# A change to a kernel

A Trainium2 kernel in raw Bass. Each change is traced through the code before it is run; then its result is given, and at the end why.

## The inputs

From the reference program:

~~~python
D_MODEL = 1024
BATCH = 1
SEQ = 512
DEPTH = 1
CHUNK = 64
POOL_WIDTH = D_MODEL // 2
POOL_GROUPS = 4
POOL_GROUP_DIM = POOL_WIDTH // POOL_GROUPS
POOL_WINDOWS = (2, 4, 8, 16)
CONV_WIDTH = D_MODEL // 2
CONV_K = 31
D_FF = 4 * D_MODEL
IN_COLS = POOL_WIDTH + 2 * CONV_WIDTH + 2 * D_MODEL
EPS = 1e-6
NSA_HEADS = 8
NSA_KV_GROUPS = 2
NSA_HPG = NSA_HEADS // NSA_KV_GROUPS
NSA_HEAD_DIM = 64
N_NSA_BRANCH = 3
CMP_LEN = 32
CMP_STRIDE = 16
CMP_HIDDEN = 128
SLC_LEN = 64
SLC_TOPK = 16
WINDOW = 512
Q_BLOCK = 128
FORCE_SCORE = 1.0e4
GLA_HEADS = 4
GLA_DK = 64
GLA_DV = 128
GLA_GATE_RANK = 16
GLA_GATE_TAU = 16.0
GLA_CHUNK = 64
ROPE_THETA = 500000.0
ROPE_DIM = NSA_HEAD_DIM // 4
D_FF_2 = (8 * D_MODEL + 3 * 256 - 1) // (3 * 256) * 256
NEG_INF = -1e30
NSA_Q_COLS = NSA_HEADS * NSA_HEAD_DIM
NSA_KV_COLS = N_NSA_BRANCH * 2 * NSA_KV_GROUPS * NSA_HEAD_DIM
NSA_GATE_COLS = NSA_HEADS * N_NSA_BRANCH
GLA_QK_COLS = GLA_HEADS * GLA_DK
GLA_V_COLS = GLA_HEADS * GLA_DV
def setup_inputs(seed=0):
    out = dict(first_inputs(seed))
    for name, value in second_inputs(seed + 1).items():
        if name != "x":
            out[name + "_2"] = value
    return out
def setup_inputs(seed=0):
    import zlib
    import numpy as np
    out = dict(_drawn_inputs(seed))
    spreads = {}
    factors = {'conv_b': 2.851,
     'conv_ln_b': 5.95,
     'norm_mix_2': 6.48,
     'cmp_pe_k_2': 8.0,
     'cmp_pe_v_2': 38.038,
     'cmp_k_w1_2': 3.97,
     'cmp_k_w2_2': 4.038,
     'gla_gate_b_2': 5.708,
     'gla_norm_2': 8.0,
     'norm_ffn_2': 17.057}
    for name, (base, spread) in spreads.items():
        noise = np.random.default_rng([zlib.crc32(name.encode()), seed]).standard_normal(out[name].shape)
        drawn = base * np.exp(spread * noise) if base else spread * noise
        out[name] = jnp.asarray(drawn.astype(out[name].dtype))
    for name, factor in factors.items():
        out[name] = (out[name] * factor).astype(out[name].dtype)
    return out
~~~

## The kernel

This version passes the check below. Parts that the changes do not touch are left out, as marked.

~~~python
import itertools
import numpy as np
import concourse.bass as bass
from concourse import mybir
from contextlib import ExitStack
P = 128
T = 512
D = 1024
KT = D // P
TT = T // P
POOL_G = 4
CONV_K = 31
# ... lines 13 to 40 left out
    def wait(self, eng, back=0):
        eng.wait_ge(self.sem, self.n - back + self.extra)
# ... lines 43 to 77 left out
def build(nc, a, out):
# ... lines 79 to 109 left out
    GT = at("gate_tanh", [2 * KT, T], f32, R1)
# ... lines 111 to 148 left out
    G = [nc.alloc_psum_tensor(f"gemm{i}", [P, T], f32) for i in range(4)]
    M = [nc.alloc_psum_tensor(f"misc{i}", [P, T], f32) for i in range(4)]
    ctx = ExitStack()
    sems = {}
    def S(name):
        if name not in sems:
            sems[name] = ctx.enter_context(nc.semaphore(name))
        return sems[name]
    raw_ready = [S(f"raw_ready{i}") for i in range(RING)]
    evac = [S(f"evacuated{i}") for i in range(4)]
# ... lines 159 to 197 left out
    def evac_at(m, i=0, per=0):
        return evac[m % 4], m // 4 + 2 + i * (per // 4)
# ... lines 200 to 279 left out
    OBHI, OBLO = at("ob_hi", [4, T], f32r, R1 + 40), at("ob_lo", [4, T], f32r, R1 + 48)
    WINDOWS_DONE = (0 + 1 + 2 + 3) + (N_UP - FIRST7) + 3 + 16
    ZP = at("cmp_windows", [2, 16, 2 * 32], f32, R1 + 48)
    PES = at("cmp_positions_swapped", [2, 16], f32, R1 + 58)
    VBD = at("v_cmp_blocks", [2, 4 * HD], f32, R1 + 82)
    W2 = [at(f"cmp_w2_{i}", [HD], f32, CB + 6 + 0.25 * i) for i in range(2)]
    HT, HX = at("cmp_tanh", [P], f32, R1 + 64.5), at("cmp_hidden", [P], f32, R1 + 65)
    HXT, KC = at("cmp_hidden_T", [4, 32], f32, R1 + 65.5), at("k_cmp", [32], f32, R1 + 60)
    PC, PCT = at("p_cmp", [TT, HEADS, 32], f32, SB), [at(f"p_cmp_T{p}", [TT, P], f32, (R1 + 84, SB + 12)[p]) for p in range(2)]
    PB = [at(f"probs{i}", [2, T], f32, SB + 4 * i) for i in range(2)]
    PT_PAIR = at("probs_T", [2, T], f32, SB + 8)
    PT = [PT_PAIR[:, i, :] for i in range(2)]
    MXC, SMC, FC = (at(n, [TT * HEADS], f32, R1 + 86 + 0.125 * j) for j, n in enumerate(("cmp_max", "cmp_sum", "cmp_factor")))
    NG = [at(f"neg_max{i}", [2], f32, R1 + 86.625 + 0.0625 * i) for i in range(2)]
    SUM = [at(f"row_sum{i}", [2], f32, R1 + 86.75 + 0.0625 * i) for i in range(2)]
    FS = [at(f"o_factor{i}", [2], f32, R1 + 86.5 + 0.0625 * i) for i in range(2)]
    OAHI, OALO = at("oa_hi", [4, T], f32r, R1 + 66), at("oa_lo", [4, T], f32r, R1 + 56)
    AHI, ALO = at("ffn_in_hi", [8, 4, T // 2], f32r, R1), at("ffn_in_lo", [8, 4, T // 2], f32r, R1 + 32)
    ASUM = at("ffn_in_sums", [4, 4, T // 2], f32, R1 + 48)
    FRAW = [at(f"ffn_raw{i}", [KT, SLAB], f32, kb) for i, kb in enumerate((R1 + 64, 48, 64))]
    FLO_ = [at(f"ffn_lo{i}", [KT, SLAB], f32r, kb) for i, kb in enumerate((R1 + 64, 48, 64))]
    FHI_ = [at(f"ffn_hi{i}", [KT, SLAB], f32r, kb) for i, kb in enumerate((56, 72))]
    FSUM = [at(f"ffn_sums{i}", [3, 4, P], f32, kb) for i, kb in enumerate((R1 + 72, 80))]
    FSUML = [at(f"ffn_sums_lo{i}", [3, 4, P], f32r, kb) for i, kb in enumerate((R1 + 72, 80))]
    FSUMH = [at(f"ffn_sums_hi{i}", [3, 4, P], f32r, kb) for i, kb in enumerate((R1 + 78, 88))]
    XGN, FUP = at("x_gained_pair", [2, T], f32, R1 + 72), at("ffn_up", [2, T], f32, R1 + 84)
    FGATE = at("ffn_gate", [2, T], f32, SB + 4)
    JP1, JU2, JU3, JU4 = (at(n, [T // 2], f32, kb) for n, kb in (("copy_p1", 86), ("join_u2", 87), ("join_u3", 94), ("join_u4", 95)))
    ACTH, ACTL = at("ffn_act_hi", [KT, T], f32r, 16), at("ffn_act_lo", [KT, T], f32r, 32)
    OTK = at("out_tokens", [TT, D], f32, R1)
    XG = at("x_gained", [KT, T], f32, R1 + 16)
    ROOT_TOK, RSTD_TOK = at("out_root", [TT], f32, SB + 12), at("out_rstd", [TT], f32, SB + 12.5)
    SQE = at("end_squares", [2, T], f32, R1 + 82)
    END, HALF = PH["fdown_end"][2], T // 2
    GE = [G[(END + q) % 4] for q in range(4)]
    OUT_BANKS = [M[0], M[1], M[2], GE[0], GE[1], M[0], M[1], M[2]]
    OUT_AT = [1, 2, 3, 4, 5, 7, 6, 8]
# ... lines 317 to 329 stand in the diff
    SIDE = [slice(0, HALF), slice(HALF, T)]
    FFN_ROOT, FFN_RSTD = 5, 3
    SF, N_W = PH["fgate0"][0], 11
    W_SLAB = [PH[f"fgate{w}"][0] - SF for w in range(N_W)]
    SEVENS = [W_SLAB[w] + n for w in range(1, N_W) for n in range(2) if w + n != 2 or n == 0]
    GATE_N, UP_N = [[SEVENS.index(W_SLAB[w] + n) for w in range(2, N_W)] for n in range(2)]
    GATE_N, UP_N = [None, 0] + GATE_N, [None, None] + UP_N
    JOINS_TO = [sum(7 if x in UP_N else 8 for x in range(n)) for n in range(len(SEVENS))]
    SEVEN_OF = {f_: n for n, f_ in enumerate(SEVENS)}
    SPLIT_AT = [SF + sum(3 if x in SEVEN_OF else 1 for x in range(f_)) for f_ in range(N_SLABS - SF + 1)]
    TILE_HI_AT, SUMS_HI_AT = (5, 6, 7, 8, 10, 11, 13, 14), (9, 12, 15, 16)
    UP7 = N_UP - FIRST7
    PRODUCTS_0, JOINED_0, COPIED_0, SUMMED_0, PARTS_0, GAINED_0 = 7 * UP7, UP_JOINS * UP7, UP7, 3 * UP7, 4, KT
    PART_OF = {1: 1, 7: 1, 5: 2, 6: 2, 4: 2, 2: 3, 3: 3}
    LEFT_OF = {1: 0, 2: 2, 4: 3, 5: 4, 6: 5, 7: 6, 3: 7}
    ORDER = (1, 6, 7, 5, 2, 4, 3)
    U2_AT, U3_AT, U4_AT, C22_AT, C11_AT, C21_AT, C12_AT, SCALED_AT = range(1, 9)
    def done_at(n, p):
        return 7 * n + ORDER.index(p) + 1
    def joined_at(n, x):
        return S("joined"), JOINED_0 + JOINS_TO[n] + x
    def p_bank(n, p):
        return M[(done_at(n, p) - 1) % 4]
    def p_read(n, p):
        return (S("copied"), COPIED_0 + n + 1) if p == 1 else joined_at(n, {6: U2_AT, 7: U3_AT, 5: C22_AT, 2: C11_AT, 4: C21_AT, 3: C12_AT}[p])
    def sums_of(n):
        return FSUM[(n + 1) % 2], FSUMH[(n + 1) % 2], FSUML[(n + 1) % 2]
    def slab_done(f_):
        return (S("products"), PRODUCTS_0 + 7 * (SEVEN_OF[f_] + 1)) if f_ in SEVEN_OF else (S("block_full"), BLOCKS_BEFORE[SF + f_ + 1])
    ffn_raw_ready = [S("up_raw_ready1"), raw_ready[0], raw_ready[1]]
    def ffn_raw_full(f_):
        n = f_ % 3
        before = ring_pieces(n - 1, SF - 1) if n else 32 * (1 + len(range(1, N_ML, 3)))
        if n == 1:
            before += 32 * len(range(2, N_ML, 3))
        return ffn_raw_ready[f_ % 3], before + 32 * (f_ // 3 + 1)
    def upper(t, k):
# ... lines 367 to 369 left out
    def _(sp):
        for t in range(TT):
            sp.dma_start(XTOK[:, t, :], a["x"][0, t * P:(t + 1) * P, :]).then_inc(S(f"x_loaded{t}"), 16)
        def load(s, pieces):
# ... lines 374 to 382 left out
            if in_mlp(s):
# ... lines 384 to 388 left out
                elif s == ML + 1:
                    sp.wait_ge(S("block_full"), PH["conv_out"][2])
                elif s == ML + 2:
# ... lines 392 to 399 left out
            elif s in PREV:
# ... lines 401 to 436 left out
        for name, n, _ in MLP_PHASES:
            for j in range(n):
# ... lines 439 to 446 left out
                elif name[0:4] == "down":
                    kt = 4 * int(name[4:])
                    load(s, [(wide(raw_of(s))[:, k:k + 2, :], w_down[:, kt + k:kt + k + 2, 2 * SLAB * j:2 * SLAB * (j + 1)]) for k in (0, 2)])
# ... lines 450 to 461 left out
        for j, q in enumerate((2, 3, 0, 1)):
            if j == 3:
                mk = BLOCKS_BEFORE[PH["nsa"][0]]
                sp.wait_ge(S("gpsimd_prepared"), 5)
                for k in (2, 4, 6, 7, 8, 9):
                    sp.wait_ge(*evac_at(mk + k))
# ... lines 468 to 482 left out
        def ffn_load(f_, pieces):
            if f_ == 0:
                sp.wait_ge(S("block_full"), BLOCKS_BEFORE[PH["wout"][0]])
            elif f_ == 1:
                sp.wait_ge(S("lo_done"), PH["wout"][0] + 4)
            elif f_ == 2:
# ... lines 489 to 514 left out
    def _(pe):
        def gemm(s, m, kts, col0, hi, lo, ready=None):
            pe.wait_ge(evac[m % 4], m // 4 + 1)
            bank, first = G[m % 4], True
            for n, kt in enumerate(kts):
                if ready:
                    ready(n)
                for w, x in ((hi_of, hi), (hi_of, lo), (lo_of, hi)):
                    last = n == len(kts) - 1 and w is lo_of
                    mm = nc.tensor.matmul(bank[:], w(s)[:, kt, col0:col0 + P], x(n), start=first, stop=last)
# ... lines 525 to 745 left out
        def up_product(u, p):
# ... lines 747 to 753 left out
            for pair in range(4):
                (ah, al), (bh, bl) = left(p, pair), up_right(u, p, pair)
                for n, (w, x) in enumerate(((bh, ah), (bh, al), (bl, ah))):
# ... lines 757 to 778 left out
                if j == 0 and n % 3 == 0:
                    pe.wait_ge(S("hlo_ready"), f_base + 3 * KT + k + 1)
                mm = nc.tensor.matmul(G[m % 4][:], w(s)[:, k, P * b:P * b + P], x(3 * KT + k), start=n == 0, stop=n == 23)
            if last == 24:
                mm.then_inc(S("block_full"), 1)
        slab(PH["up2"][0], h(HHI), h(HLO))
        for j in range(2):
            mlp_down(0, j)
        slab(PH["up3"][0], h(HHI), h(HLO))
        for u in range(FIRST7, N_UP):
            for p in UP_ORDER:
                if u == FIRST7 and p == 6:
                    pe.wait_ge(S("ffn_sums_split"), 4)
                up_product(u, p)
            if f"down{u // 2 - 1}" in PH and u % 2 == 0:
                for j in range(2):
                    mlp_down(u // 2 - 1, j)
        for first, last in ((0, 18), (18, 24)):
            for b in range(2):
                end_block_part(0, b, first, last)
        for j in (1, 2):
            for b in range(2):
                end_block_part(j, b, 0, 24)
        pe.wait_ge(S("lo_done"), PH["down_end"][0] + 4)
        down_end(0, 0, 24)
        down_end(1, 0, 24)
        down_end(2, 0, 6)
        pe.wait_ge(S("sq_added"), 2 * KT)
        half_mean(0, SQA[:], True, False)
        pe.wait_ge(S("ysq_ready"), KT)
        half_mean(0, SQ[1][:], False, True).then_inc(S("left_mean"), 1)
        down_end(2, 6, 24)
        pe.wait_ge(S("left_inverted"), 2)
        half_spread(0, M[1])
        down_end(3, 0, 24)
        misc = [Count(x) for x in read]
        def take(b):
# ... lines 816 to 822 stand in the diff
            s = s0 + j
            slab(s, h(HHI), h(HLO))
        def first_in():
            blocks = [(s0, 0, m0), (s0 + 1, 0, m0 + 1), (s0 + 1, P, m0 + 2)]
            pe.wait_ge(S("lo_done"), s0 + 2)
            for _, _, m in blocks:
                pe.wait_ge(evac[m % 4], m // 4 + 1)
            for half in range(2):
                for k in range(KT):
                    if half:
                        pe.wait_ge(S("u_hi_ready"), k + 1)
                    else:
                        pe.wait_ge(S("hi_left"), KT + k + 1)
                    for s, c0, m in blocks:
                        for w in (hi_of,) if s == s0 else (hi_of, lo_of):
                            nc.tensor.matmul(G[m % 4][:, SIDE[half]], w(s)[:, k, c0:c0 + P], UHI[:, k, SIDE[half]],
                                             start=half == 0 and k == 0 and w is hi_of, stop=False)
                    if half == 0 and k == 3:
                        half_mean(1, SQA[:], True, False)
                        pe.wait_ge(S("right_squared"), 1)
                        half_mean(1, SQ[0][:], False, False)
                        pe.wait_ge(S("right_squared"), 2)
                        half_mean(1, SQ[1][:], False, True).then_inc(S("mean_ready"), 1)
                    if half == 0 and k == 5:
                        pe.wait_ge(S("rows_inverted"), 3)
                        pe.wait_ge(S("right_read"), 3)
                        half_spread(1, M[2])
            for k in range(KT):
                pe.wait_ge(S("u_lo_ready"), k + 1)
                for s, c0, m in blocks:
                    mm = nc.tensor.matmul(G[m % 4][:], hi_of(s)[:, k, c0:c0 + P], ULO[:, k, :], start=False, stop=k == KT - 1)
                    if k == KT - 1:
                        mm.then_inc(S("block_full"), 1)
        first_in()
        for k in range(KT):
            pe.wait_ge(S("x1_squared"), KT + k + 1)
            mm = mean_rows(Y[:, k, :], k == 0, k == KT - 1)
# ... lines 860 to 862 left out
        pe.wait_ge(*evac_at(m0))
# ... lines 864 to 877 left out
        def v_head(hd):
            pe.wait_ge(*evac_at(BLOCKS_BEFORE[s0 + 3] + hd))
# ... lines 880 to 911 left out
        def v_branch(i):
            pe.wait_ge(*evac_at(BLOCKS_BEFORE[s0 + 7] + 3 + 2 * i))
# ... lines 914 to 916 left out
        for k in range(8):
            if k in (4, 6):
                half(7 + k // 2, 0, lambda: v_branch(k // 2 - 2), 4)
            elif k < LEVELS:
# ... lines 921 to 928 left out
        misc[0].wait(pe)
        misc[1].wait(pe)
# ... lines 931 to 939 left out
        misc[2].wait(pe)
        misc[3].wait(pe)
# ... lines 942 to 967 left out
        pe.wait_ge(*evac_at(BLOCKS_BEFORE[s0 + 11] + 1))
# ... lines 969 to 988 left out
        misc[2].wait(pe)
        nc.tensor.transpose(take(3)[:, 0:P], HX[:], IDENT[:]).then_inc(S("hidden_T"), 1)
        gate_part(6, 0, 8)
        misc[3].wait(pe)
# ... lines 993 to 996 left out
        bank = take(1)
        for g in range(2):
            mm = nc.tensor.matmul(bank[0:32, 64 * g:64 * g + 64], HXT[:, 2 + g, :], W2[1][:], start=True, stop=True)
        mm.then_inc(S("cmp_full"), 1)
        gate_part(6, 8, 12)
        misc[0].wait(pe)
        pe.wait_ge(S("masks_ready"), 1)
        banks = take(2), take(3)
        for g in range(2):
            nc.tensor.matmul(banks[g][:].rearrange("p (t h n) -> p t h n", h=4, n=32), IDENTB[:],
                             CMPMB[:].unsqueeze(2).broadcast_to([P, TT, 4, 32]), start=True, stop=False)
        for t in range(TT):
            for q in range(4):
                o = P * t + 32 * q
                for g in range(2):
                    mm = nc.tensor.matmul(banks[g][:, o:o + N_CMP], QR[64 * g:64 * g + 64, q, t * P:(t + 1) * P],
                                          KC[64 * g:64 * g + 64, 0:N_CMP], start=False, stop=t == TT - 1 and q == 3)
                    if t == TT - 1 and q == 3:
                        mm.then_inc(S("cmp_scores"), 1)
        gate_part(6, 12, 24)
        gate_block(7)
        pe.wait_ge(S("cmp_scaled"), 2)
        for t in range(TT):
            bank = take(t // 2) if t % 2 == 0 else bank
            for g in range(2):
                mm = nc.tensor.transpose(bank[:, (2 * (t % 2) + g) * P:(2 * (t % 2) + g + 1) * P],
                                         PC[:].rearrange("p t h n -> p t (h n)")[:, t, P * g:P * (g + 1)], IDENT[:])
            mm.then_inc(S("probs_T_full"), 1)
        sM, _, mM, _ = PH["merge_a"]
        def gate_matmuls(first, last):
            for x in range(first, last):
                bl, kt, n = x // 24, x % 24 // 3, x % 3
                m, s = mM + bl, sM + bl // 2
                if x % 48 == 0:
                    pe.wait_ge(S("lo_done"), s + 1)
                if x % 24 == 0:
                    if bl < 2:
# ... lines 1034 to 1043 stand in the diff
        def scores(step):
            t, i, q = step // 8, step % 8 // 4, step % 4
            banks, w = SCORE[step % 2], t * P
            if step >= 2:
                pe.wait_ge(S("exp_done"), 2 * step - 2)
            for g in range(2):
                rows = slice(64 * g, 64 * g + 64)
                nc.tensor.matmul(banks[g][:, 0:w + P], QT[rows, q, w:w + P], KR[rows, i, 0:w + P],
                                 start=True, stop=True).then_inc(S("scores_full"), 1)
        def transpose_probs(step, g):
            t, q = step // 8, step % 4
            pe.wait_ge(S("probs_scaled"), 2 * step + g + 1)
            bank = take(PT_BANK[step][g])
            for kb in range(t + 1):
                mm = nc.tensor.transpose(bank[:, kb * P:(kb + 1) * P], PB[q % 2][:, g, kb * P:(kb + 1) * P], IDENT[:])
            mm.then_inc(S("probs_T_full"), 1)
        def transpose_both(step):
            t, q = step // 8, step % 4
            pe.wait_ge(S("probs_scaled"), 2 * step + 2)
            bank = take(PT_BANK[step][0])
            for g in range(2):
                for kb in range(t + 1):
                    mm = nc.tensor.transpose(bank[:, g * HALF + kb * P:g * HALF + (kb + 1) * P], PB[q % 2][:, g, kb * P:(kb + 1) * P], IDENT[:])
                mm.then_inc(S("probs_T_full"), 1)
        def cmp_values(t):
            if t:
                pe.wait_ge(S("oa_lo_ready"), t)
            else:
                take(3)
            for q in range(4):
                for g in range(2):
                    nc.tensor.matmul(M[3][HD * g:HD * g + HD, q * P:(q + 1) * P], VBD[:, g, HD * q:HD * q + HD],
# ... lines 1076 to 1083 stand in the diff
                                          PT[g][:, kb * P:(kb + 1) * P], start=False, stop=step % 8 == 7 and kb == t)
            mm.then_inc(S("pv_done"), 1)
        pe.wait_ge(S("ropes_ready"), 6)
        gate_matmuls(0, GATE_AHEAD)
        misc[0].wait(pe)
        misc[1].wait(pe)
        scores(0)
        for b in range(mM - 4, mM):
            if b % 4 >= 2:
                pe.wait_ge(*evac_at(b))
        scores(1)
        gate_matmuls(GATE_AHEAD, GATE_DONE[0])
        for step in range(STEPS):
            if step < 16:
# ... lines 1098 to 1106 stand in the diff
                cmp_values(step // 8)
            values(step)
        gate_matmuls(GATE_DONE[STEPS], 8 * 24)
        pe.wait_ge(S("oa_lo_ready"), TT)
        s0, _, b0, _ = PH["branch2"]
        for j in range(4):
            pe.wait_ge(S("lo_done"), s0 + j + 1)
            for b in range(4):
                if j == 0 and b in (1, 2):
                    pe.wait_ge(*evac_at(mM + 5 + b))
                hi, lo = ((OAHI, OALO), (OBHI, OBLO))[b % 2]
                gemm(s0 + j, b0 + 4 * j + b, range(4 * (b % 2), 4 * (b % 2) + 4), P * (b // 2), h(hi), h(lo))
        run("wout", h(HHI), h(HLO), ready=h_ready(H2 + KT))
        fbase = H2 + 2 * KT
        def right_of(t, tsum, p, pair):
            if p in (5, 6, 4):
                return tsum[:, (5, 6, 4).index(p), pair, :]
            c0 = P * (p in (7, 3))
            return t[:, 2 * pair + (p in (2, 3)), c0:c0 + P]
        def product(n, p):
            f_, (_, sums_hi, sums_lo) = SEVENS[n], sums_of(n)
            pe.wait_ge(S("lo_done"), SPLIT_AT[f_] + PART_OF[p])
            earlier = done_at(n, p) - 5
            if earlier >= 0:
                pe.wait_ge(*p_read(earlier // 7, ORDER[earlier % 7]))
            bank, a_ = p_bank(n, p), LEFT_OF[p]
            for pair in range(4):
                hi = right_of(FHI_[f_ % 2], sums_hi, p, pair)
                lo = right_of(FLO_[f_ % 3], sums_lo, p, pair)
                for i, (w_, x) in enumerate(((hi, AHI), (hi, ALO), (lo, AHI))):
                    mm = nc.tensor.matmul(bank[:, 0:HALF], w_, x[:, a_, pair, :], start=pair == 0 and i == 0,
                                          stop=pair == 3 and i == 2)
            mm.then_inc(S("products"), 1)
        def up_block(w, b, between=lambda k: None):
            f_, m = W_SLAB[w] + 1, PH[f"fup{w}"][2] + b
            if b == 0:
                pe.wait_ge(S("lo_done"), SPLIT_AT[f_] + 1)
# ... lines 1144 to 1246 left out
        pe.wait_ge(*evac_at(END))
        pe.wait_ge(*evac_at(END + 1))
# ... lines 1249 to 1255 left out
        pe.wait_ge(*evac_at(END + 2))
# ... lines 1257 to 1272 left out
    def _(act):
        act.dma_start(SETUP[:], a["setup"].rearrange("p (n c) -> p n c", c=P)).then_inc(S("setup_loaded"), 16)
        root = Count(S("root_ready"))
        def mlp_hi_space(s):
            if s == ML:
                act.wait_ge(S("block_full"), BLOCKS_BEFORE[PH["up2"][0]])
            elif s == ML + 1:
# ... lines 1280 to 1282 left out
        def split_hi(s):
            if s < N_SLABS:
# ... lines 1285 to 1287 left out
                elif s in HI_AFTER:
# ... lines 1289 to 1291 left out
                elif s in PREV:
# ... lines 1293 to 1335 left out
        def merge_gate(j, m, i):
            full(m, i, 4)
            nc.scalar.activation(GT[:, j + (m - j - 12) + 4 * i, :], G[m % 4][:], ACT.Tanh, scale=0.5).then_inc(evac[m % 4], 1)
        for c in range(CC):
# ... lines 1340 to 1343 left out
            if c >= 2:
                act.wait_ge(*evac_at(m - 5))
            nc.scalar.activation(SG[c % 2][:], G[m % 4][:], ACT.Tanh, scale=0.5).then_inc(evac[m % 4], 1)
        for j in range(2):
            split_hi(CC + j + 1)
            for b in range(2):
# ... lines 1350 to 1353 left out
                elif g == 0:
# ... lines 1355 to 1357 left out
        def last_gates(s):
            for m in (2 * s, 2 * s + 1):
                full(m)
                nc.scalar.activation(GT[:, m - 12, :], G[m % 4][:], ACT.Tanh, scale=0.5).then_inc(evac[m % 4], 1)
# ... lines 1362 to 1372 left out
        nc.scalar.activation(GT[:, 14, :], G[2][:], ACT.Tanh, scale=0.5).then_inc(evac[2], 1)
# ... lines 1374 to 1379 left out
        nc.scalar.activation(GT[:, 15, :], G[3][:], ACT.Tanh, scale=0.5).then_inc(evac[3], 1)
# ... lines 1381 to 1384 left out
        for c in range(CC):
# ... lines 1386 to 1388 left out
            nc.scalar.activation(SQ[c % 2][:], CV[:, c, :], ACT.Tanh, scale=0.5).then_inc(S("ln_tanh"), 1)
# ... lines 1390 to 1449 left out
        def up_square(t):
            if t < 2 * FIRST7:
                act.wait_ge(*evac_at(PH[f"up{t // 2}"][2] + t % 2))
# ... lines 1453 to 1490 left out
        def last_square(base):
            def evacuate(j, m, i):
                act.wait_ge(*evac_at(m, i, 4))
# ... lines 1494 to 1502 left out
        for k in range(KT):
# ... lines 1504 to 1509 left out
            elif k % 2 == 0:
# ... lines 1511 to 1546 left out
        for k in range(KT):
# ... lines 1548 to 1558 left out
            act.wait_ge(*evac_at(b0 + k))
# ... lines 1560 to 1591 left out
        A_, same = nc.scalar.activation, Count(S("scalar_step"))
# ... lines 1593 to 1603 left out
        A_(GTH[:], M[1][:, 0:TT * 32].rearrange("p (t n) -> p t n", n=32)[:, :, 0:24], ACT.Tanh, scale=0.5).then_inc(read[1], 1)
        split(4)
        for j in range(2):
            act.wait_ge(read[2 + j], 1)
# ... lines 1608 to 1615 left out
        act.wait_ge(*evac_at(m0 + 3))
        act.wait_ge(*evac_at(m0 + 4))
# ... lines 1618 to 1620 left out
        def v_out(hd):
            act.wait_ge(S("v_T"), hd + 1)
            A_(VG[:, :, hd, :], M[hd][:].rearrange("p (c d) -> p c d", d=P), ACT.Copy).then_inc(read[hd], 1)
# ... lines 1624 to 1628 left out
        def r_out(hd):
            full(m0 + 9 + hd)
            A_(RG[:, hd, :], G[(m0 + 9 + hd) % 4][:], ACT.Tanh, scale=0.5).then_inc(S("branch_tanh"), 1)
# ... lines 1632 to 1652 left out
        for k in range(7):
            for i in range(2):
                if k == 4 + 2 * i:
                    act.wait_ge(S("vb_T"), i + 1)
                    A_(VT[:, i, :, :], M[0][:].rearrange("p (c d) -> p c d", d=P), ACT.Copy).then_inc(read[0], 1)
# ... lines 1658 to 1662 left out
            elif k == LEVELS - 2:
# ... lines 1664 to 1676 left out
        def gate_out(x):
            m = BLOCKS_BEFORE[s0 + 12] + x
            copy_out(m, GT[:, KT + (x + 4) % KT, :], ACT.Tanh, scale=0.5)
        q_out(7)
        split(12)
        for j in range(2):
            act.wait_ge(S("k_T"), j + 1)
            A_(KTOK[:, :, j * P:(j + 1) * P], M[j][:].rearrange("p (c d) -> p c d", d=P), ACT.Copy).then_inc(read[j], 1)
        q_out(8)
        q_out(9)
        split(13)
        act.wait_ge(S("gla_out_full"), 4)
        for hd in range(GLA_H):
            A_(OSB[:, hd, :], M[hd][:], ACT.Copy).then_inc(read[hd], 1)
        for hd in range(GLA_H):
            act.wait_ge(read[hd], (13, 12, 12, 12)[hd])
            A_(SQH[hd], OSB[:, hd, :], ACT.Square).then_inc(S("gla_sq_ready"), 1)
        act.wait_ge(S("gla_mean"), GLA_H)
        A_(RS4[:], M[0][:], ACT.Sqrt, bias=EPSB[:]).then_inc(read[0], 1)
        split(14)
        A_(TMP16[:, 0:1], EPSB[:], ACT.Tanh)
        for hd in range(GLA_H):
            act.wait_ge(S("ob_ready"), hd + 1)
            A_(OBHI[:, hd, :], OSB[:, hd, :], ACT.Copy, scale=0.5).then_inc(S("ob_hi_ready"), 1)
            gate_out(hd)
        split(15)
        act.wait_ge(S("late_full"), GLA_H + 1)
        A_(HT[:], M[2][:, 0:P], ACT.Tanh, scale=0.5).then_inc(S("branch_tanh"), 1)
        act.wait_ge(S("hidden_T"), 1)
        A_(HXT[:].rearrange("p k n -> p (k n)"), M[3][:, 0:P], ACT.Copy).then_inc(read[3], 1)
        act.wait_ge(S("ob_lo_ready"), 4)
        gate_out(4)
        gate_out(5)
        split(16)
        for g in range(2):
            act.wait_ge(read[2 + g], 15)
            x = PC[:, :, 4 * g:4 * g + 4, :]
            A_(x, x, ACT.Exp).then_inc(S("cmp_probs"), 1)
        for p in range(2):
            act.wait_ge(S("probs_T_full"), 2 * (p + 1))
            A_(PCT[p][:], M[p][:].rearrange("p (c d) -> p c d", d=P), ACT.Copy).then_inc(read[p], 1)
        gate_out(6)
        gate_out(7)
# ... lines 1720 to 1726 stand in the diff
            for g in range(2):
                act.wait_ge(S("neg_ready"), 2 * step + g + 1)
                if step >= 2:
                    act.wait_ge(S("probs_T_full"), 2 * step + 1 + g)
                A_(PB[q % 2][:, g, 0:w], SCORE[step % 2][g][:, 0:w], ACT.Exp, bias=NG[q % 2][:, g:g + 1],
                   accum_out=SUM[q % 2][:, g:g + 1]).then_inc(S("exp_done"), 1)
        def scale_probs(step):
            t, q = step // 8, step % 4
            act.wait_ge(S("factor_ready"), step + 1)
            for g in range(2):
                x = PB[q % 2][:, g, 0:(t + 1) * P]
                A_(x, x, ACT.Copy, scale=FS[q % 2][:, g:g + 1]).then_inc(S("probs_scaled"), 1)
        def oa_hi(t):
            act.wait_ge(S("pv_done"), 8 * t + 8)
            A_(OAHI[:, :, t * P:(t + 1) * P], M[3][:].rearrange("p (q n) -> p q n", n=P), ACT.Copy).then_inc(S("oa_hi_ready"), 1)
        probs(0)
# ... lines 1743 to 1764 stand in the diff
            if k % 2 == 0:
                split_hi(s0 + k // 2 + 1)
            act.wait_ge(S("merged_ready"), KT + k + 1)
            A_(HHI[:, k, :], HS[k % 2][:], ACT.Copy, scale=0.5).then_inc(S("hhi_ready"), 1)
        def x_square(base):
            def evacuate(j, m, i):
                act.wait_ge(*evac_at(m, i, 4))
                act.wait_ge(S("sq_added"), base + max(j, 1) + 4 * i)
                A_(SQ[j % 2][:], XT[:, j + 4 * i, :], ACT.Square).then_inc(S("ysq_ready"), 1)
            return evacuate
        s0, _, b0, _ = PH["wout"]
        last = x_square(2 * KT)
        def hi_space(f_):
            if f_ == 0:
                act.wait_ge(S("lo_done"), PH["wout"][0] + 3)
            elif f_ == 1:
                act.wait_ge(S("block_full"), BLOCKS_BEFORE[PH["wout"][0] + 3])
            else:
                act.wait_ge(*slab_done(f_ - 2))
        def even_hi(f_):
            hi_space(f_)
            act.wait_ge(S("summed"), SUMMED_0 + 2 * SEVEN_OF[f_] + 1)
            A_(upper(FHI_[f_ % 2], 0), upper(FRAW[f_ % 3], 0), ACT.Copy).then_inc(S("hi_done"), 1)
        def sums_hi(f_):
            act.wait_ge(S("summed"), SUMMED_0 + 2 * SEVEN_OF[f_] + 2)
            sums, sums_h, _ = sums_of(SEVEN_OF[f_])
            A_(sums_h[:], sums[:], ACT.Copy).then_inc(S("hi_done"), 1)
        def odd_hi(f_):
            A_(upper(FHI_[f_ % 2], 1), upper(FRAW[f_ % 3], 1), ACT.Copy).then_inc(S("hi_done"), 1)
        def down_hi(f_):
            if f_ < N_SLABS - SF:
                hi_space(f_)
                act.wait_ge(*ffn_raw_full(f_))
                A_(part(FHI_[f_ % 2], SF + f_), part(FRAW[f_ % 3], SF + f_), ACT.Copy).then_inc(S("hi_done"), 1)
        def gained(tile):
            if tile >= 2:
                act.wait_ge(S("ffn_in_part"), PARTS_0 + tile // 2)
# ... lines 1802 to 1805 left out
        for k in range(KT):
# ... lines 1807 to 1813 left out
            act.wait_ge(*evac_at(b0 + k))
# ... lines 1815 to 1838 left out
        def gate_tanh(w, b):
            act.wait_ge(*joined_at(GATE_N[w], SCALED_AT))
            A_(SQ[b][:], FGATE[:, b, :], ACT.Tanh, scale=0.5).then_inc(S("ffn_tanh"), 1)
        def act_hi(w, b):
            if w >= 2:
                act.wait_ge(S("ffn_gated"), 2 * w - 3 + b)
            else:
                act.wait_ge(*evac_at(PH[f"fup{w}"][2] + b))
            A_(ACTH[:, (2 * w + b) % KT, :], FUP[:, b, :], ACT.Copy, scale=0.5).then_inc(S("fhi_ready"), 1)
        for b in range(2):
            act.wait_ge(*evac_at(PH["fgate0"][2] + b))
            A_(SQ[b][:], FGATE[:, b, :], ACT.Tanh, scale=0.5).then_inc(S("ffn_tanh"), 1)
# ... lines 1851 to 1891 left out
        def end_square(q):
            act.wait_ge(*evac_at(END + q))
# ... lines 1894 to 1912 left out
    def _(dve):
        V = nc.vector
# ... lines 1915 to 1921 left out
        step = Count(S("vector_step"))
# ... lines 1923 to 1994 left out
        def weave(n, *channels):
            while n and any(taps_done[c] < CONV_K for c in channels):
                for c in channels:
# ... lines 1998 to 2001 left out
                    if k == 0:
                        dve.wait_ge(*evac_at(2 * c))
# ... lines 2004 to 2013 left out
        def glu(c):
            m = 2 * c
            dve.wait_ge(*evac_at(m + 1))
# ... lines 2017 to 2065 left out
        def gated(name, k, side):
            m = PH[name][2] + k
            full(m)
            gt = GT[:, k + KT * side, :]
# ... lines 2070 to 2107 left out
        def merge(name, hi_base, scale):
            s0, n, b0, bps = PH[name]
            for i in range(n // 2):
                for j in range(2):
                    split_lo(s0 + j + 1 + 2 * i)
                    for q in range(2):
                        k = 2 * j + q
                        for side in range(2):
                            m = b0 + 4 * j + 2 * q + side
                            full(m, i, 8)
                            gt = GT[:, k + 4 * i + KT * side, :]
# ... lines 2119 to 2148 left out
        dve.wait_ge(*evac_at(mw + KT - 1))
# ... lines 2150 to 2367 left out
        dve.wait_ge(read[1], 1)
        V.tensor_scalar(GATES[:], GTH[:], 0.5, 0.5, MUL, ADD)
        dve.wait_ge(S("gpsimd_prepared"), 1)
        for j in range(2):
            dve.wait_ge(S("decay_in"), j + 1)
            V.tensor_scalar(QL[:, j, :], M[2 + j][:], col("gla_gate_b_2", j), None, ADD).then_inc(read[2 + j], 1)
# ... lines 2374 to 2405 left out
        def pick(l):
            for hd in range(GLA_H):
                dve.wait_ge(S("level_full"), 4 * l + hd + 1)
                if l < LEVELS:
# ... lines 2410 to 2412 left out
                    V.copy_predicated(late, mask, M[hd][:, 0:T // 2].rearrange("p (r b x) -> p r b x", r=2, x=h)).then_inc(read[hd], 1)
                else:
# ... lines 2415 to 2417 left out
                    ins.then_inc(read[hd], 1)
# ... lines 2419 to 2442 left out
        for j in range(2):
# ... lines 2444 to 2449 left out
            V.scalar_tensor_tensor(ST[:, j, 2, :], ST[:, j, 1, :], EL[:, j, 2:3], u[:, 2 * P:3 * P], MUL, ADD).then_inc(read[2 + j], 1)
# ... lines 2451 to 2458 left out
        dve.wait_ge(read[0], 14)
# ... lines 2460 to 2463 left out
        def gla_normed(hd):
            b = (hd + 1) % 4
            dve.wait_ge(S("late_full"), hd + 1)
            V.scalar_tensor_tensor(OSB[:, hd, :], OSB[:, hd, :], col("gla_norm_2"), M[b][:], MUL, MUL).then_inc(read[b], 1)
            dve.wait_ge(read[b], (15, 13, 13, 13)[b])
# ... lines 2469 to 2480 left out
        V.scalar_tensor_tensor(HX[:], HT[:], 1.0, M[2][:, 0:P], ADD, MUL).then_inc(read[2], 1)
# ... lines 2482 to 2484 left out
        V.tensor_scalar(KC[:, 0:N_CMP], M[0][:, 0:N_CMP], 0.5, None, MUL).then_inc(read[0], 1)
# ... lines 2486 to 2490 left out
        ins.then_inc(read[1], 1)
        for hd in range(GLA_H):
            dve.wait_ge(S("ob_hi_ready"), hd + 1)
            V.scalar_tensor_tensor(OBLO[:, hd, :], OSB[:, hd, :], 0.5, f(OBHI[:, hd, :]), MUL, SUB).then_inc(S("ob_lo_ready"), 1)
        for g in range(2):
            x = M[2 + g][:].rearrange("p (t h n) -> p t h n", h=4, n=32)
            mx = MXC[:, 16 * g:16 * g + 16].rearrange("p (t h) -> p t h", h=4)
            dve.wait_ge(S("cmp_scores"), g + 1)
            step.inc(V.reduce_max(mx, x, AX.X))
            step.wait(dve)
            step.inc(V.tensor_scalar(mx, mx, -1e29, None, MAX))
            step.wait(dve)
            V.tensor_tensor(PC[:, :, 4 * g:4 * g + 4, :], x, mx.unsqueeze(3).broadcast_to([P, TT, 4, 32]), SUB).then_inc(read[2 + g], 1)
        for g in range(2):
            sm = SMC[:, 16 * g:16 * g + 16].rearrange("p (t h) -> p t h", h=4)
            dve.wait_ge(S("cmp_probs"), g + 1)
            step.inc(V.reduce_sum(sm, PC[:, :, 4 * g:4 * g + 4, :], AX.X))
            step.wait(dve)
            step.inc(V.tensor_scalar(sm, sm, 1e-30, None, MAX))
            step.wait(dve)
            step.inc(V.reciprocal(sm, sm))
            step.wait(dve)
            step.inc(V.tensor_tensor(FC[:].rearrange("p (t h) -> p t h", h=HEADS)[:, :, 4 * g:4 * g + 4], sm,
                                     GATES[:, :, 12 * g:12 * g + 12:3], MUL))
        for g in range(2):
            x = PC[:, :, 4 * g:4 * g + 4, :]
            step.wait(dve, 1 - g)
            V.tensor_tensor(x, x, FC[:].rearrange("p (t h) -> p t h", h=HEADS)[:, :, 4 * g:4 * g + 4].unsqueeze(3).broadcast_to([P, TT, 4, 32]),
                            MUL).then_inc(S("cmp_scaled"), 1)
        split(16)
        def row_max(s):
            w = (s // 8 + 1) * P
            for g in range(2):
                dve.wait_ge(S("scores_full"), 2 * s + g + 1)
                diagonal = SCORE[s % 2][g][:, w - P:w]
                V.tensor_tensor(diagonal, diagonal, CAUS32[:], ADD).then_inc(S("masked"), 1)
            for g in range(2):
                dve.wait_ge(S("masked"), 2 * s + g + 1)
                V.reduce_max(NG[s % 2][:, g:g + 1], SCORE[s % 2][g][:, 0:w], AX.X, negate=True).then_inc(S("neg_ready"), 1)
        def probs_copy(s, g):
# ... lines 2531 to 2537 stand in the diff
            b = PT_BANK[s][0]
            V.tensor_copy(PT_PAIR[:, :, 0:w], M[b][:].rearrange("p (g n) -> p g n", n=HALF)[:, :, 0:w]).then_inc(read[b], 1)
        def factor(s):
            t, i, q = s // 8, s % 8 // 4, s % 4
            dve.wait_ge(S("exp_done"), 2 * s + 2)
            step.inc(V.reciprocal(FS[q % 2][:], SUM[q % 2][:]))
            step.wait(dve)
            V.tensor_tensor(FS[q % 2][:], FS[q % 2][:], GATES[:, t, 3 * q + 1 + i:24:12], MUL).then_inc(S("factor_ready"), 1)
        def oa_lo(t):
            dve.wait_ge(S("oa_hi_ready"), t + 1)
            cols = slice(t * P, (t + 1) * P)
            V.tensor_tensor(OALO[:, :, cols], M[3][:].rearrange("p (q n) -> p q n", n=P), f(OAHI[:, :, cols]), SUB).then_inc(S("oa_lo_ready"), 1)
        row_max(0)
        row_max(1)
        factor(0)
        for s in range(STEPS):
            if s < 16:
# ... lines 2555 to 2566 stand in the diff
        dve.wait_ge(S("lo_done"), PH["branch2"][0] + 1)
        merge("branch2", 4 * KT, 0.5)
        def add_to_x(j, m, i):
            full(m, i, 4)
            x = XT[:, j + 4 * i, :]
            V.tensor_tensor(x, x, G[m % 4][:], ADD).then_inc(evac[m % 4], 1)
        def even_lo(f_):
            dve.wait_ge(S("hi_done"), SPLIT_AT[f_] + 1)
            V.tensor_tensor(upper(FLO_[f_ % 3], 0), upper(FRAW[f_ % 3], 0), f(upper(FHI_[f_ % 2], 0)), SUB).then_inc(S("lo_done"), 1)
        def sums_lo(f_):
            dve.wait_ge(S("hi_done"), SPLIT_AT[f_] + 2)
            sums, sums_h, sums_l = sums_of(SEVEN_OF[f_])
            V.tensor_tensor(sums_l[:], sums[:], f(sums_h[:]), SUB).then_inc(S("lo_done"), 1)
        def odd_lo(f_):
            dve.wait_ge(S("hi_done"), SPLIT_AT[f_] + 3)
            V.tensor_tensor(upper(FLO_[f_ % 3], 1), upper(FRAW[f_ % 3], 1), f(upper(FHI_[f_ % 2], 1)), SUB).then_inc(S("lo_done"), 1)
        def down_lo(f_):
            if f_ < N_SLABS - SF:
                dve.wait_ge(S("hi_done"), SPLIT_AT[f_] + 1)
                V.tensor_tensor(part(FLO_[f_ % 3], SF + f_), part(FRAW[f_ % 3], SF + f_), f(part(FHI_[f_ % 2], SF + f_)), SUB).then_inc(S("lo_done"), 1)
        X11, X12, X21, X22 = (XGN[:, b, SIDE[half]] for half in range(2) for b in range(2))
        def input_sums(pair):
            dve.wait_ge(S("x_gained"), GAINED_0 + 2 * pair + 2)
            s1, s2, s3, s4 = (ASUM[:, n, pair, :] for n in range(4))
            step.inc(V.tensor_tensor(s1, X21, X22, ADD))
            V.tensor_tensor(s3, X11, X21, SUB)
            step.wait(dve)
            step.inc(V.tensor_tensor(s2, s1, X11, SUB))
            step.wait(dve)
            V.tensor_tensor(s4, X12, s2, SUB).then_inc(S("ffn_in_part"), 1)
        def input_sums_lo(pair):
            dve.wait_ge(S("ffn_in_hi"), SUMS_HI_AT[pair])
            V.tensor_tensor(ALO[:, 4:8, pair, :], ASUM[:, :, pair, :], f(AHI[:, 4:8, pair, :]), SUB).then_inc(S("ffn_sums_split"), 1)
        def ffn_in_lo(k):
            dve.wait_ge(S("ffn_in_hi"), TILE_HI_AT[k])
            a_ = slice(2 * (k % 2), 2 * (k % 2) + 2)
            V.scalar_tensor_tensor(ALO[:, a_, k // 2, :], XT[:, k, :].rearrange("p (a n) -> p a n", n=HALF), col("norm_ffn_2", k),
                                   f(AHI[:, a_, k // 2, :]), MUL, SUB).then_inc(S("ffn_in_lo"), 1)
# ... lines 2605 to 2746 left out
        def end_add(q):
# ... lines 2748 to 2750 left out
            dve.wait_ge(*evac_at(END + q))
# ... lines 2752 to 2765 left out
    def _(pool):
# ... lines 2767 to 2769 left out
        def window_sum(g):
            pool.wait_ge(*evac_at(2 * CC + g))
            src = UP[g % 2]
            for l in range(g + 1):
# ... lines 2774 to 2777 left out
                elif g:
# ... lines 2779 to 2794 left out
        def merge_sum(name, base, lo_base):
            s0, n, b0, bps = PH[name]
            for i in range(n // 2):
                for k in range(4):
                    m = b0 + 2 * k + 1
                    pool.wait_ge(*evac_at(m, i, 8))
                    pool.wait_ge(*evac_at(m - 1, i, 8))
                    pool.wait_ge(S("hlo_ready"), lo_base + k - 1 + 4 * i)
                    Q.tensor_tensor(HS[k % 2][:], GT[:, k + 4 * i, :], GT[:, KT + k + 4 * i, :], ADD).then_inc(S("merged_ready"), 1)
        for k in range(KT):
            pool.wait_ge(*evac_at(PH["pool_out"][2] + k))
            pool.wait_ge(*evac_at(PH["conv_out"][2] + k))
            if k >= 2:
                pool.wait_ge(S("hlo_ready"), KT + k - 1)
            Q.tensor_tensor(HS[k % 2][:], GT[:, k, :], GT[:, KT + k, :], ADD).then_inc(S("merged_ready"), 1)
# ... lines 2810 to 2865 left out
        for j in range(2):
            pool.wait_ge(*evac_at(PH["small"][2] + 3 + j))
# ... lines 2868 to 2880 left out
        def cos_part(n):
            x = KR[:, n, :] if n < 2 else QR[:, n - 2, :]
            pool.wait_ge(*evac_at(mk + (2, 4, 6, 7, 8, 9)[n]))
# ... lines 2884 to 2895 left out
        for kv in range(2):
            pool.wait_ge(*evac_at(mk + kv))
# ... lines 2898 to 2976 left out
~~~

## The check

Each version is built for the chip and then run in the instruction-level simulator with its race detector on. The run must end, and the outputs must be finite and agree with the reference within bounds. A version can fail by a data race, a semaphore race, a deadlock, NaN or inf, wrong values, a read of memory that it has not written, or a refusal by the build. The simulator fills memory that was never written with NaN and refuses most reads of bytes that still belong to an earlier tile.

## Change 1, to the kernel above

~~~diff
--- before.py
+++ after.py
@@ -317,13 +317,16 @@
     MEAN_BANKS = [M[3], GE[2]]
     X_BANKS = G + M[1:4] + [G[2]]
     X_ORDER = (2, 0, 1, 3, 4, 5, 6, 7)
-    read = [S(f"misc_read{i}") for i in range(4)]
+    read = [S(f"misc_read{i}") for i in range(4)] + [S("second_T_read")]
+    T_BANKS = M + [G[1]]
     STEPS = 8 * TT
     SCORE = [M[0:2], G[2:4]]
-    PT_BANK = [(2, 2)] * (STEPS - 2) + [(2, 0)] * 2
+    PT_BANK = [(2, 2)] * 16 + [(2, 4)] * (STEPS - 18) + [(2, 0)] * 2
+    GATE_BANK = [0, 1, 0, 1, 0, 0, 0, 1]
     GATE_AHEAD, GATE_FIRST, GATE_LAST = 5, 17, 16
-    SHARES = [0] + list(itertools.accumulate(2 if s and s % 8 == 0 else 1 for s in range(STEPS)))
-    GATE_DONE = [GATE_FIRST + (8 * 24 - GATE_FIRST - GATE_LAST) * n // SHARES[-1] for n in SHARES]
+    SHARES = [0] + list(itertools.accumulate(2 if s == 8 else 1 for s in range(16)))
+    GATE_DONE = [GATE_FIRST + (4 * 24 - GATE_FIRST) * n // SHARES[-1] for n in SHARES]
+    GATE_DONE += [4 * 24 + n for n in itertools.accumulate([5, 5, 5, 5, 4] * 3 + [24 - GATE_LAST])]
     BLOCK_STEP = [next((n for n in range(STEPS) if GATE_DONE[n + 1] >= 24 * (bl + 1)), STEPS) for bl in range(8)]
     A_OUT_STEP = [n + 2 if n % 8 == 6 else n + 1 for n in BLOCK_STEP]
     H2, F2 = 7 * KT, 4 * KT
@@ -816,7 +819,7 @@
             if misc[b].n or misc[b].extra:
                 misc[b].wait(pe)
             misc[b].n += 1
-            return M[b]
+            return T_BANKS[b]
         hlo = H2
         s0, _, m0, _ = PH["small"]
         def plain(j):
@@ -1034,10 +1037,14 @@
                         for b in range(mM - 4, mM):
                             if b % 4 == bl:
                                 pe.wait_ge(*evac_at(b))
+                    elif bl < 5:
+                        pe.wait_ge(*evac_at(m - 2))
+                    elif bl < 7:
+                        pe.wait_ge(*evac_at(m - 1))
                     else:
-                        pe.wait_ge(*evac_at(m - 2))
+                        misc[4].wait(pe)
                 w, y = ((hi_of, HHI), (hi_of, HLO), (lo_of, HHI))[n]
-                mm = nc.tensor.matmul(G[bl % 2][:], w(s)[:, kt, P * (bl % 2):P * (bl % 2) + P], y[:, kt, :],
+                mm = nc.tensor.matmul(G[GATE_BANK[bl]][:], w(s)[:, kt, P * (bl % 2):P * (bl % 2) + P], y[:, kt, :],
                                       start=x % 24 == 0, stop=x % 24 == 23)
                 if x % 24 == 23:
                     mm.then_inc(S("block_full"), 1)
@@ -1076,8 +1083,8 @@
                                      PCT[t // 2][:, 2 * (t % 2) + g, :], start=q == 0, stop=False)
         def values(step):
             t, i, q = step // 8, step % 8 // 4, step % 4
-            misc[2].wait(pe)
-            misc[0].wait(pe)
+            for b in PT_BANK[step]:
+                misc[b].wait(pe)
             for kb in range(t + 1):
                 for g in range(2):
                     mm = nc.tensor.matmul(M[3][HD * g:HD * g + HD, q * P:(q + 1) * P], VT[:, i, kb, g * HD:g * HD + HD],
@@ -1098,9 +1105,11 @@
                 scores(step + 2)
                 transpose_both(step)
             else:
-                transpose_probs(step, 0)
                 if step + 2 < STEPS:
                     scores(step + 2)
+                if step == 16:
+                    pe.wait_ge(*evac_at(mM + 3))
+                transpose_probs(step, 0)
                 transpose_probs(step, 1)
             gate_matmuls(GATE_DONE[step], GATE_DONE[step + 1])
             if step % 8 == 0:
@@ -1720,7 +1729,7 @@
         sM, _, mM, _ = PH["merge_a"]
         def a_out(bl):
             full(mM + bl)
-            A_(GT[:, bl, :], G[bl % 2][:], ACT.Tanh, scale=0.5).then_inc(evac[(mM + bl) % 4], 1)
+            A_(GT[:, bl, :], G[GATE_BANK[bl]][:], ACT.Tanh, scale=0.5).then_inc(evac[(mM + bl) % 4], 1)
         def probs(step):
             t, q = step // 8, step % 4
             w = (t + 1) * P
@@ -1743,22 +1752,26 @@
         probs(1)
         scale_probs(0)
         for step in range(STEPS):
+            if step and step % 8 == 0:
+                oa_hi(step // 8 - 1)
             if step + 1 < STEPS:
                 scale_probs(step + 1)
-            if step and step % 8 == 0:
-                oa_hi(step // 8 - 1)
+            for bl in range(3, 7):
+                if step == BLOCK_STEP[bl]:
+                    a_out(bl)
             if step + 2 < STEPS:
                 probs(step + 2)
             if step == 0:
                 split_hi(sM + 1)
             for bl in range(8):
                 if step == A_OUT_STEP[bl]:
-                    a_out(bl)
+                    if bl not in range(3, 7):
+                        a_out(bl)
                     if bl % 2:
                         split_hi(sM + bl // 2 + 2)
         oa_hi(TT - 1)
         for bl in range(8):
-            if A_OUT_STEP[bl] >= STEPS:
+            if A_OUT_STEP[bl] >= STEPS and bl not in range(3, 7):
                 a_out(bl)
         s0 = PH["branch2"][0]
         for k in range(KT):
@@ -2531,7 +2544,7 @@
             w = (s // 8 + 1) * P
             dve.wait_ge(S("probs_T_full"), 4 + 2 * s + g + 1)
             b = PT_BANK[s][g]
-            V.tensor_copy(PT[g][:, 0:w], M[b][:, 0:w]).then_inc(read[b], 1)
+            V.tensor_copy(PT[g][:, 0:w], T_BANKS[b][:, 0:w]).then_inc(read[b], 1)
         def probs_copy_both(s):
             w = (s // 8 + 1) * P
             dve.wait_ge(S("probs_T_full"), 4 + 2 * s + 2)
@@ -2555,12 +2568,11 @@
                 probs_copy_both(s)
             else:
                 probs_copy(s, 0)
+                probs_copy(s, 1)
+            if s and s % 8 == 0:
+                oa_lo(s // 8 - 1)
             if s + 1 < STEPS:
                 factor(s + 1)
-            if s and s % 8 == 0:
-                oa_lo(s // 8 - 1)
-            if s >= 16:
-                probs_copy(s, 1)
             if s + 2 < STEPS:
                 row_max(s + 2)
         oa_lo(TT - 1)
~~~

### Trace

1. The hunks in order.
- Constants: `read` gains a fifth semaphore `second_T_read`. `T_BANKS = M + [G[1]]`. `PT_BANK` is (2,2) for steps 0-15, (2,4) for 16-29, (2,0) for 30-31. `GATE_BANK` is new; `SHARES` and `GATE_DONE` are changed.
- `take` returns `T_BANKS[b]`.
- `gate_matmuls`: the bank comes from `GATE_BANK`, with a new bank for block 5 and new entry waits for blocks 5-7.
- `values`: waits on the banks of `PT_BANK[step]`.
- PE loop from step 16: `scores(step + 2)` comes first, then `evac_at(mM + 3)` at step 16, then both transposes.
- `a_out`: bank changed. In the ACT loop, `oa_hi` goes before `scale_probs`, and blocks 3-6 leave at `BLOCK_STEP`.
- DVE: `probs_copy` reads `T_BANKS`. Both copies come first, then `oa_lo`, then `factor`.

2. Schedule numbers. `STEPS` = 32. `SHARES` is 0..8, 10..17, so 17 entries ending at 17. `GATE_DONE[0..16]` = 17, 21, 26, 30, 35, 40, 44, 49, 54, 63, 68, 72, 77, 82, 86, 91, 96. The appended list has 16 entries: 101, 106, 111, 116, 120, ..., 144 at index 26, 168 at 31, 176 at 32. The length is 33 and 176 = 192 - 16, so `GATE_DONE[step + 1]` is always in range and the tail call covers 176..192. `BLOCK_STEP` = 1, 6, 10, 15, 20, 25, 30, 32. `A_OUT_STEP` = 2, 8, 11, 16, 21, 26, 32, 33.

3. Is each block evacuated exactly once? Blocks 0, 1, 2 leave at ACT steps 2, 8, 11; blocks 3-6 at 15, 20, 25, 30; block 7 after the loop (33 >= 32, not in 3..6). Block 6 has `A_OUT_STEP` 32 but is excluded from the tail, so it is not doubled. `evac[(mM + bl) % 4]` rises in block order on one queue.

4. Gate bank reuse. Block 2 (G0) waits for block 0, block 3 (G1) for block 1, block 4 (G0) for block 2, all by `evac_at(m - 2)`. Blocks 5 and 6 (G0) wait for blocks 4 and 5 by `evac_at(m - 1)`. Block 7 (G1) starts at x = 168 in PE step 31 and waits `misc[4]`, whose n is then 14 (steps 16-29). `probs_copy(29, 1)` gives the 14th increment, so the wait is met and G1's last reader has ended.

5. Does a transpose reach G1 while block 3 lives there? Block 3 finishes at x = 95 in PE step 15. `a_out(3)` is in ACT step 15 and increments `evac[(mM+3)%4]`; PE waits for that value at step 16 before its first `take(4)`. That first take has n = 0 and needs no read wait. Later ones wait for the previous copy through `misc[b].wait(pe)`. PE writes and DVE reads of G1 never overlap. The accumulations of blocks 4-6 sit in G0, so a transpose clearing G1's written bits harms nothing; block 7 begins with `start`.

6. Can that step 16 wait deadlock? `a_out(3)` stands behind `scale_probs(16)`, which needs `factor(16)` from DVE s=15. That needs exp of 16, issued at ACT step 14. The full block needs PE step 15, whose transposes need `scale_probs(15)` from ACT step 14. PE's `scores(18)` needs exp of 16 only. No cycle appears. After `a_out(3)`, `probs(17)` needs `row_max(17)` (DVE s=15) and the transposes of step 15, both available.

7. The other early evacuations. At ACT step 20, `a_out(4)` waits on PE step 20's gate matmuls. PE step 20 needs exp of 20, `probs_scaled` of 20 (ACT step 19) and copies of 19, none behind `a_out(4)`. Block 5 starts in PE step 21, after that step's transposes, whose scale is ahead of `a_out(4)` on ACT. Steps 25/26 repeat the pattern. At step 30, ACT runs `scale_probs(31)` first, then `a_out(6)`; PE step 30 needs only step 30's scales.

8. The moved `oa_hi`/`oa_lo`. ACT step 8 waits `pv_done` 8, from `values(7)`, which needs DVE copy 7 only. DVE s=8 copies 8 (PE transposes it before `cmp_values(1)`), then `oa_lo(0)`, then `factor(9)`. `scale_probs(9)` sits after `oa_hi(0)`, so `factor(9)` behind `oa_lo(0)` is not circular. At s=16 both copies precede `oa_lo(1)`, and PE issues both transposes before `cmp_values(2)` waits `oa_lo_ready` 2. Step 24 is alike.

9. Do the moved scores overwrite anything? `scores(step+2)` waits `exp_done` 2*step+2, so both exps of `step` are over, and `row_max` preceded them. M0 takes T(30,1) only after `probs_scaled` 62, hence after exp of 30. T(31,1) goes through `take(0)` and waits for copy(30,1).

10. PT and `values`. Copy (s,g) waits `probs_T_full` 4+2s+g+1; the matmuls of `values(s-1)` are earlier on PE, and the Trainium skill's TensorE page says matmuls complete in program order, so PT is free. `values` waits {2}, {2,4} or {2,0}, exactly the copies it reads. The dropped `misc[0]` wait had guarded `PCT[0]`'s copy too, but `misc[0].wait(pe)` before `scores(0)` remains. The order of PB, FS and SUM is kept: `probs(step)` waits on the transposes two steps back, and `factor(s+1)` waits for exps that ACT runs after `scale_probs(s)`.

11. Weight slabs. `split_hi` of sM+2, sM+3, sM+4 occurs at ACT steps 8, 16, 26; slabs sM, sM+1, sM+2 are consumed by PE steps 6, 15, 25. PE first needs slabs sM+1, sM+2, sM+3 at steps 6, 16, 26, after `split_hi` at ACT steps 0, 8, 16. The matching low split is in left-out lines.

12. After attention. Does branch2 overwrite G0 before block 6 is out? PE waits `oa_lo_ready` TT, which follows `oa_hi(3)`, behind `a_out(6)` on ACT's strict FIFO; `evac_at(mM + 6)` is also waited. G1's last tenant is block 7, as before, under the same `evac_at(mM+7)`. `read[2]` now ends with fewer increments; the printed absolute waits on it (15, 13) all come earlier, and PE's counts follow `take`. Later left-out lines are not judged.

13. Legality. G1 is [P, 512] fp32 like M2, widths reach 512, and transposes and copies keep their engines. One semaphore is added; the total is not printed.

14. Nothing found fails. The riskiest new access is the first transpose into G1 at step 16, closed by `pe.wait_ge(*evac_at(mM + 3))`; its return to block 7 is closed by `misc[4].wait(pe)`. The forecast is a pass, with left-out uses of `read` as the residual risk.

Verdict before the run: it passes the check (chance of passing: 88 in 100).

### Result

The version passed the check. It also gave the right result on a Trainium2 chip.

## Why change 1 passed

A near version deadlocked:

~~~text
DeadlockException: Deadlock detected!
simulate(): machine quiescent with 21 timeline(s) still parked — deadlock:
  core 0 I-10862: parked on SemWait { wait: SyncWait { sync_type: semaphore, id: 238, ant_name: Some("factor_ready"), wait_mode: sem_ge_imm, wait_value: Some(9), wait_reg: None }, receive_overhead_ns: 8 }
  core 0 I-13345: parked on SemWait { wait: SyncWait { sync_type: semaphore, id: 194, ant_name: Some("probs_T_full"), wait_mode: sem_ge_imm, wait_value: Some(20), wait_reg: None }, receive_overhead_ns: 7 }
[cut]
~~~

From that version to this one:

~~~diff
--- before.py
+++ after.py
@@ -1038,9 +1038,9 @@
                             if b % 4 == bl:
                                 pe.wait_ge(*evac_at(b))
-                    elif bl in (5, 6):
+                    elif bl < 5:
+                        pe.wait_ge(*evac_at(m - 2))
+                    elif bl < 7:
                         pe.wait_ge(*evac_at(m - 1))
                     else:
-                        pe.wait_ge(*evac_at(mM + 2))
-                    if bl == 7:
                         misc[4].wait(pe)
                 w, y = ((hi_of, HHI), (hi_of, HLO), (lo_of, HHI))[n]
@@ -1772,5 +1772,5 @@
         oa_hi(TT - 1)
         for bl in range(8):
-            if A_OUT_STEP[bl] >= STEPS:
+            if A_OUT_STEP[bl] >= STEPS and bl not in range(3, 7):
                 a_out(bl)
         s0 = PH["branch2"][0]
~~~

The place most easily broken is the entry wait of a gate block. In this version block 2 takes G0 after `elif bl < 5:` / `pe.wait_ge(*evac_at(m - 2))`, so it waits for block 0, which `a_out(0)` evacuates at ACT step 2.

In the near version blocks 2, 3, 4 and 7 fell to `pe.wait_ge(*evac_at(mM + 2))`. For block 2 that is its own evacuation. `a_out(2)` first needs the block full, and its matmuls stand behind the wait. `GATE_DONE[6]` = 44 and `GATE_DONE[7]` = 49, so PE meets x = 48 in step 6, after that step's transposes, and never reaches step 7.

The message agrees. `probs_T_full` 20 is 4 + 2·7 + 2, the wait of `probs_copy_both(7)`. `factor_ready` 9 is the wait of `scale_probs(8)`, whose `factor(8)` stands behind that copy on DVE. The parked PE wait is not in the printed part of the message; it is likely among the cut lines. The deciding rule comes from the code: a wait must not need an increment that only later work of the same queue makes possible.

G1 is kept safe by `pe.wait_ge(*evac_at(mM + 3))` before the first transpose and by `misc[4].wait(pe)` before block 7. Removing either was not run.

The trace in hindsight. The forecast was right. Step 4 decided it: it ties blocks 2, 3 and 4 to blocks 0, 1 and 2, and closes block 7 with the 14th read of G1. Steps 5 to 8 find no cycle, and their step numbers recount correctly.

Step 12 is incomplete: "the printed absolute waits on it (15, 13)". For `read[2]` the printed waits are 1, 12, 13 and 15. All stand before the attention loop, so its conclusion holds.

Step 11 left the low splits to unprinted lines, and steps 12 and 13 left later uses of `read` and the semaphore total open. The pass settles these for the simulator, and the chip run gave the right result.

To carry over. When blocks are moved to other PSUM banks, compute for every block which earlier block its entry wait names, and check that this evacuation can happen before the waiting queue goes on.
